# Two-layer block: gated recurrence, convolution, two attentions, modulated feed-forward networks

A Trainium2 kernel in Tile, and a series of changes to it. Each change is traced through the code, then its result is given.

The kernel runs as a sequence of strips, each a product of 256 tokens with up to 512 weight columns, split into units, mostly of four k-tiles. Weights and activations are split into a high and a low F32R part, and TensorE sums the products into the PSUM tags mm0 and mm1, two slots each. Each strip's `evac` or staged `each` reads the sums with VectorE and ScalarE, and follow-up work such as transposes, splits and modulation runs in Python generators that `advance` steps once each. SBUF pools are opened and released as the phases change, so a later pool takes the bytes of an earlier one. Instructions keep the order in which the code issues them, the framework derives the waits from each tile's accesses in that order, and hooks such as `need_mix` and `settle` step generators until their output has been issued.

## The inputs

The reference program's inputs, by name, type and shape:

~~~text
x: float32 [1, 256, 2048]
attn_norm_w: float32 [1, 2048]
w_in: float32 [1, 2048, 8192]
lb_fwd: float32 [1, 1024]
lb_bwd: float32 [1, 1024]
hgrn_norm_w: float32 [1, 1024]
conv_w: float32 [1, 3, 1024]
w_out: float32 [1, 2048, 2048]
ffn_norm_w: float32 [1, 2048]
w_gate_up: float32 [1, 2048, 11264]
w_down: float32 [1, 5632, 2048]
final_norm_w: float32 [2048]
c_2: float32 [1, 2048]
positions_2: int32 [1, 256]
w_ada_2: float32 [1, 2048, 12288]
b_ada_2: float32 [1, 12288]
g_norm1_2: float32 [1, 2048]
g_norm2_2: float32 [1, 2048]
w_in_2: float32 [1, 2048, 8256]
g_q_latent_2: float32 [1, 512]
g_kv_latent_2: float32 [1, 512]
w_uq_2: float32 [1, 512, 1536]
w_ukv_2: float32 [1, 512, 2048]
g_q_head_2: float32 [1, 192]
g_k_head_2: float32 [1, 192]
w_proj_mla_2: float32 [1, 1024, 2048]
w_proj_sb_2: float32 [1, 1024, 2048]
w_out_2: float32 [1, 2048, 2048]
w_ffn_in_2: float32 [1, 2048, 11264]
w_ffn_out_2: float32 [1, 5632, 2048]
~~~

## The kernel

This version passes the check below. Parts that the changes do not touch are left out, as marked.

~~~python
from collections import deque
import numpy as np
import concourse.bass as bass
import concourse.tile as tile
from concourse import mybir
F32 = mybir.dt.float32
F32R = mybir.dt.float32r
BF16 = mybir.dt.bfloat16
I32 = mybir.dt.int32
U8 = mybir.dt.uint8
AF = mybir.ActivationFunctionType
ALU = mybir.AluOpType
AX = mybir.AxisListType
PSUM = bass.MemoryType.PSUM
P = 128
D = 2048
NT = 2
NFF = 44
EPS = 1e-6
LEVELS = (64, 32, 16, 8, 4, 2, 1)
NEG = -1e30
TWO_PI = float(2 * np.pi)
VEC = {}
# ... lines 24 to 31 left out
NVEC = _n
CON = {}
# ... lines 34 to 37 left out
NCON = _n
def constants():
    i = np.arange(P)
    con = np.zeros((P, NCON), np.float32)
    def put(name, m):
        o, w = CON[name]
        con[:, o:o + w] = m
# ... lines 45 to 73 left out
def col(v):
    return np.asarray(v).reshape(-1, P).T
# ... lines 76 to 117 left out
class Strip:
    def __init__(self, srcs, kts, lhs, evac, pre=None, n=512, hooks=None, extra=None, each=None, norm=None):
        self.srcs, self.kts, self.lhs, self.evac, self.pre, self.n = srcs, kts, lhs, evac, pre, n
        self.hooks, self.extra, self.each, self.norm = hooks or {}, extra, each, norm
class Ada:
    def __init__(self, src, chunk, k):
        self.src, self.chunk, self.k = src, chunk, k
class Half:
    pass
class Build:
    AHEAD = 3
    TAIL = 4
    NRAW = 4
    NSPLIT = 4
    def __init__(self, tc, a, out, dbg=None, stop=None):
        self.tc, self.nc, self.a, self.out = tc, tc.nc, a, out
        self.dbg, self.stop = dbg or {}, stop
        self.gens, self.open, self.ada_gens = [], [], []
        self.uid = 0
        self.table = None
    def nm(self, s):
        self.uid += 1
        return f"{s}_{self.uid}"
    def dump(self, name, ap):
        if name in self.dbg:
            self.nc.sync.dma_start(self.dbg[name], ap)
    def pool(self, name, bufs=1, side=None, space=None):
        kw = {}
        if space is not None:
            kw["space"] = space
        else:
            kw["side"] = side or "left"
            kw["reuse_waits"] = "tile"
        p = self.tc.alloc_tile_pool(name=name, bufs=bufs, **kw)
        self.open.append(p)
        return p
    def release(self, p):
        self.open.remove(p)
        p.release()
    def t(self, pool, shape, tag, dt=F32, bufs=None):
        kw = {} if bufs is None else {"bufs": bufs}
        return pool.tile(list(shape), dt, tag=tag, name=self.nm(tag), **kw)
    def aux(self, shape=(P, 512)):
        return self.aux_pool.tile(list(shape), F32, tag="aux", name=self.nm("aux"))
    def spawn(self, gen):
        self.gens.append(gen)
        return gen
    def advance(self):
        for g in list(self.gens):
            try:
                next(g)
            except StopIteration:
                self.gens.remove(g)
    def finish(self, gen):
        while gen in self.gens:
            self.advance()
    def high(self, hi, src, scale=None):
        if scale is None:
            self.nc.scalar.copy(hi, src)
        else:
            self.act(hi, src, AF.Copy, scale=scale)
    def low(self, hi, lo, src, scale=None):
        nc = self.nc
        if scale is None:
            nc.vector.tensor_tensor(out=lo, in0=src, in1=hi.bitcast(F32), op=ALU.subtract)
        else:
            nc.vector.scalar_tensor_tensor(
                out=lo, in0=src, scalar=scale, in1=hi.bitcast(F32), op0=ALU.mult, op1=ALU.subtract)
    def split(self, *parts):
        for hi, lo, src, scale in parts:
            self.high(hi, src, scale)
        yield
        for hi, lo, src, scale in parts:
            self.low(hi, lo, src, scale)
# ... lines 192 to 251 left out
    def load(self):
        while self.loaded < len(self.items) and self.loaded < self.taken + self.NRAW:
            it = self.items[self.loaded]
            it.raw = self.wpool.tile([P, 1024], F32, tag="raw", name=self.nm("raw"), bufs=self.NRAW)
# ... lines 256 to 269 left out
    def convert_high(self):
# ... lines 271 to 279 left out
        hi = self.wpool.tile([P, 1024], F32R, tag="whi", name=self.nm("whi"), bufs=self.NSPLIT)
        lo = self.wpool.tile([P, 1024], F32R, tag="wlo", name=self.nm("wlo"), bufs=self.NSPLIT)
# ... lines 282 to 290 left out
    def convert_to(self, n):
        while self.done < min(len(self.halves), n):
            self.convert_high()
            self.convert_low()
    def open_sums(self, s):
        if s.pre is not None:
            s.pre()
        s.acc = [self.mm.tile([P, 512], F32, tag=f"mm{t}", name=self.nm("mm")) for t in range(NT)]
# ... lines 299 to 351 left out
    def boundary(self, at):
# ... lines 353 to 370 left out
        self.norm_low(1, 0)
        each = s.each(1, s.acc[1])
        next(each)
        self.convert_high()
        self.norm_high(2, 0)
        next(each)
        self.norm_low(2, 0)
        self.convert_low()
        next(each)
        self.convert_high()
        next(each)
        self.norm_high(3, 0)
        self.convert_low()
        self.norm_low(3, 0)
        for _ in each:
            pass
        s.evac(s.acc)
        self.products(s2, head, (0,))
# ... lines 389 to 394 left out
        self.norm_gen = self.spawn(self.norm_rest())
        for q in range(n):
            if q + 1 < n:
                self.norm_high(q + 1, 1)
                self.norm_low(q + 1, 1)
            self.products(s2, head[q:q + 1], (1,))
            self.convert_to(at + 2 * n + q + 1)
            self.advance()
    def evacuate(self, s):
        if s.each is None:
            s.evac(s.acc)
            return
        g = self.evac_gen(s)
        next(g)
        self.spawn(g)
    def evac_gen(self, s):
        each = [s.each(t, s.acc[t]) for t in range(NT)]
        for i, stages in enumerate((1, 2, 2)):
            if i:
                yield
            for _ in range(stages):
                for e in each:
                    next(e, None)
        s.evac(s.acc)
    def ada_unit(self, it):
        nc, e = self.nc, it.ada
        if e.k == 0:
            self.ada_acc = self.t(self.xpool, (P, 1024), "acc", bufs=2)
        acc = self.ada_acc
        c = self.cact[:, e.k:e.k + 1]
        if e.k == 0:
            nc.vector.tensor_scalar(out=acc, in0=it.raw, scalar1=c, scalar2=None, op0=ALU.mult)
        else:
            nc.vector.scalar_tensor_tensor(out=acc, in0=it.raw, scalar=c, in1=acc, op0=ALU.mult, op1=ALU.add)
        if e.k == 15:
            self.ada_gens.append(self.spawn(self.ada_end(e.chunk, acc, self.ada_gens[-1:])))
    def ada_end(self, half, acc, before):
        nc = self.nc
        chunk, o8 = half // 2, 8 * (half % 2)
        def put(j, v):
            if chunk in (2, 5):
                g = self.gts[chunk][:, (half % 2) * 1024 + j * 256:(half % 2) * 1024 + (j + 1) * 256]
                nc.vector.tensor_tensor(out=g, in0=g, in1=v, op=ALU.add)
                return
            v = v.rearrange("p (a b) -> p a b", b=P)
            nc.vector.tensor_tensor(out=v, in0=v, in1=self.ident.unsqueeze(1).to_broadcast([P, 2, P]), op=ALU.mult)
            dst = self.mod[chunk][:, o8 + 2 * j:o8 + 2 * j + 2]
            nc.vector.tensor_reduce(out=dst, in_=v, axis=AX.X, op=ALU.add)
        yield
        while any(g in self.gens for g in before):
            yield
        for j in range(4):
            while chunk in (2, 5) and chunk not in self.gts:
                yield
            a = acc[:, j * 256:(j + 1) * 256]
            hi, lo = [self.t(self.xpool, (P, 256), f"acc{i}", F32R) for i in range(2)]
            nc.scalar.copy(hi, a)
            if j:
                put(j - 1, v)
            yield
            nc.vector.tensor_tensor(out=lo, in0=a, in1=hi.bitcast(F32), op=ALU.subtract)
            yield
            v = self.aux((P, 256))
            nc.tensor.matmul(v, lhsT=self.ones_r, rhs=hi, start=True, stop=False)
            nc.tensor.matmul(v, lhsT=self.ones_r, rhs=lo, start=False, stop=True)
        yield
        put(3, v)
        if chunk in (0, 1, 3, 4):
            yield
            o = VEC["b_ada"][0] + 16 * chunk + o8
            dst = self.mod[chunk][:, o8:o8 + 8]
            nc.vector.tensor_tensor(out=dst, in0=self.vecs[:, o:o + 8], in1=dst, op=ALU.add)
            if chunk in (1, 4):
                nc.vector.scalar_tensor_tensor(
                    out=dst, in0=dst, scalar=1.0, in1=self.vec("g1" if chunk == 1 else "g2")[:, o8:o8 + 8],
                    op0=ALU.add, op1=ALU.mult)
    def setup(self):
        nc, a = self.nc, self.a
        L, R = "left", "right"
        self.mm = self.pool("mm", bufs=2, space=PSUM)
        self.aux_pool = self.pool("auxp", bufs=4, space=PSUM)
        self.const = self.pool("const")
        self.small = self.pool("small")
        self.wpool = self.pool("weights")
        c = self.const
        self.vecs = self.t(c, (P, NVEC), "vecs")
        self.ident = self.t(c, (P, P), "ident")
        self.ones = self.t(c, (P, P), "ones")
        self.mhalf = self.t(c, (P, 16), "mhalf")
        self.cact = self.t(c, (P, 16), "cact")
        self.r = self.t(c, (P, 2), "r_in")
        self.ss = self.t(c, (P, 2), "ss_in")
        self.r2 = self.t(c, (P, 2), "r_ffn")
        nc.vector.memset(self.ones, 1.0)
        nc.scalar.preload_act_table_set("natural_log_exp_and_others")
        self.table = "el"
        nc.vector.memset(self.mhalf, -0.5)
        self.one = self.ones[:, 0:1]
        self.mixfp = self.pool("mixed")
        self.mixf = self.t(self.mixfp, (P, 16, 256), "mixf")
        self.xtp = self.pool("xT")
        self.xT = [self.t(self.xtp, (P, 16, 256), f"xT{i}", F32R) for i in range(2)]
        self.p1 = self.pool("p1", side="right")
        p1 = self.p1
        self.dec = self.t(p1, (P, 2304), "dec", F32R)
        self.msk = self.t(p1, (P, 7 * P), "msk", U8)
        nc.sync.dma_start(self.vecs, a["vec"])
        kx = self.t(p1, (P, 2 * 7 * P), "Kx")
        qx = self.t(p1, (P, 2 * 7 * P), "Qx")
        st = [x[:, i * 512:(i + 1) * 512] for x in (kx, qx) for i in range(3)]
        st += [self.t(p1, (P, 2 * 448), "E", bufs=3)[:, :512] for _ in range(2)]
        self.xraw = st
        self.xpairs = deque()
        self.sq = self.t(p1, (P, 2, 512), "tok", bufs=2).rearrange("p a b -> p (a b)")[:, :512]
        self.spawn(self.setup2())
    def load_x(self, q):
        self.nc.sync.dma_start(self.xraw[q], self.a["xt"][:, q * 512:(q + 1) * 512])
        self.xpairs.append((q, self.xraw[q]))
    def split_x(self, q, raw):
        nc = self.nc
# ... lines 515 to 525 left out
    def setup2(self):
        nc, a = self.nc, self.a
        p1 = self.p1
        yield
        nc.sync.dma_start(self.ident, a["con"][:, :P])
        for _ in range(5):
            yield
# ... lines 533 to 565 left out
    def layer1_tiles(self):
        p1 = self.p1
        self.g = [[self.t(p1, (P, 2, 512), f"g{d}{i}", F32R) for i in range(2)] for d in range(2)]
    def evac_fz(self, d, hf):
        def evac(acc):
            nc, p1 = self.nc, self.p1
            z = self.t(p1, (P, 2, 512), "z")
            for t in range(NT):
                nc.vector.tensor_scalar(out=z[:, t], in0=acc[t], scalar1=self.r[:, t:t + 1], scalar2=None, op0=ALU.mult)
            if hf == 0:
                self.spawn(self.gate_bound_cols(d))
            self.kfree[(d, hf)] = self.spawn(self.fz_gen(d, hf, z))
# ... lines 578 to 645 left out
        def evac(acc):
            if hf == 0:
                self.act(self.cact, self.vec("c"), AF.Silu)
            q = self.t(self.p1, (P, 2, 512), "tok", bufs=2)
            for t in range(NT):
                self.act(q[:, t], acc[t], AF.Silu, scale=self.r[:, t:t + 1])
            self.qfree[hf] = self.spawn(self.q_gen(hf, q))
# ... lines 653 to 662 left out
        def evac(acc):
            if hf == 1:
                self.finish(self.hg[0])
            self.v = self.t(self.p1, (P, 2, 512), "v")
            for t in range(NT):
                self.act(self.v[:, t], acc[t], AF.Copy, scale=self.r[:, t:t + 1])
            self.hg[hf] = self.spawn(self.hgrn(hf))
        return evac
    def evac_gate(self, hf):
        def evac(acc):
            self.sg[hf] = self.t(self.p1, (P, 2, 512), "sg")
            for t in range(NT):
                self.act(self.sg[hf][:, t], acc[t], AF.Silu, scale=self.r[:, t:t + 1])
        return evac
    def evac_c(self, hf):
        def evac(acc):
            self.cu = self.t(self.p1, (P, 2, 512), "tok", bufs=2)
            for t in range(NT):
                self.act(self.cu[:, t], acc[t], AF.Copy, scale=self.r[:, t:t + 1])
        return evac
    def evac_h(self, hf):
        def evac(acc):
            u = self.cu
            for t in range(NT):
                self.nc.vector.scalar_tensor_tensor(
                    out=u[:, t], in0=acc[t], scalar=self.r[:, t:t + 1], in1=u[:, t], op0=ALU.mult, op1=ALU.mult)
            self.yc[hf] = u.rearrange("p a b -> p (a b)").rearrange("p (a b) -> p a b", a=4)
            self.conv[hf] = self.spawn(self.conv_gen(hf, u, self.yc[hf]))
# ... lines 691 to 706 left out
    def evac_b(self, hf):
        def evac(acc):
            b = self.t(self.p1, (P, 2, 512), "tok", bufs=2)
            for t in range(NT):
                self.act(b[:, t], acc[t], AF.Copy, scale=self.r[:, t:t + 1])
            self.bgen[hf] = self.spawn(self.b_gen(hf, b, self.yc[hf]))
        return evac
    def b_gen(self, hf, b, y):
        nc = self.nc
        yield
        ps = self.transposes(b)
        yield
        for a in range(2):
            k = 8 + 4 * hf + 2 * a
            nc.vector.tensor_tensor(out=self.mixf[:, k:k + 2], in0=y[:, 2 * a:2 * a + 2], in1=ps[a], op=ALU.mult)
        if hf == 0:
            while any(self.kfree[(d, 1)] in self.gens for d in range(2)):
                yield
            yield from self.mix_first_gen()
    def hgrn(self, hf):
        nc, p1 = self.nc, self.p1
        while any(g in self.gens for g in (self.kfree[(0, hf)], self.kfree[(1, hf)], self.qfree[hf])):
            yield
        two = lambda ap, h: ap.rearrange("p a (b two i) -> p a b two i", two=2, i=h)
        groups = [(d, side) for d in range(2) for side in range(2)]
        A, B = (0, 1, 2, 3), (4, 5, 6)
        todo = {}
        def at(step, f, *args):
            todo.setdefault(step, []).append((f, args))
        class Pair:
            pass
        def open_pair(c):
            c.pt = self.t(p1, (P, 2, 2, P), "pt")
# ... lines 740 to 743 left out
        def decays(c, it, d, side, t):
            m = self.dec[:, (2 * d + side) * 448:(2 * d + side + 1) * 448]
            it["pd"] = []
            for h in c.heads:
                pd = self.aux()
                for part in range(2):
                    nc.tensor.matmul(pd[:, :448], lhsT=self.g[d][part][:, t, h * P:(h + 1) * P], rhs=m,
                                     start=part == 0, stop=part == 1)
                it["pd"].append(pd)
        def exps(c, it):
            it["e"] = self.t(p1, (P, 2, 448), "E", bufs=3)
            for hh in range(2):
                self.act(it["e"][:, hh], it["pd"][hh][:, :448], AF.Exp)
        def products(c, it, box, d, side, t):
            if "x" not in box:
                box["x"] = [self.t(p1, (P, 2, 7, P), n) for n in ("Kx", "Qx")]
            x = box["x"][side]
            half = 1 - d if side else d
            src = self.qT if side else self.kT[d]
            ts = slice(t * P, (t + 1) * P)
            for lv, h in enumerate(LEVELS):
                nc.vector.tensor_tensor(
                    out=two(x[:, :, lv], h)[:, :, :, half],
                    in0=it["e"][:, :, lv * 64:(lv + 1) * 64].rearrange("p a (b i) -> p a b i", i=h),
                    in1=two(src[:, c.hs, ts], h)[:, :, :, half], op=ALU.mult)
        def decays128(c, it, t):
            it["pd"] = pd = self.aux((P, 2, 2, P))
# ... lines 771 to 845 left out
    def hgrn_tail(self, hf, pr, heads, pt, po):
# ... lines 847 to 864 left out
        self.rstd(rs, ss, P, 4)
        while self.sg[hf] is None:
            yield
        yield
        for t in range(NT):
            for hh, h in enumerate(heads):
                i = 2 * t + hh
                c = slice(hh * P, (hh + 1) * P)
# ... lines 873 to 877 left out
        yield
        for hh, h in enumerate(heads):
            k = 4 * hf + h
            self.act(self.mixf[:, k], ps[:, hh], AF.Copy, scale=self.vec("hgrn_norm", k))
    def layer1_strips(self):
        a = self.a
        lhs = lambda k, t: (self.xT[0][:, k, t * P:(t + 1) * P], self.xT[1][:, k, t * P:(t + 1) * P])
        order = [("fz0", 0), ("fz1", 0), ("q", 0), ("v", 0), ("gate", 0), ("c", 0), ("h", 0)]
        order += [("fz0", 1), ("fz1", 1), ("q", 1), ("v", 1), ("b", 0), ("gate", 1), ("c", 1), ("h", 1), ("b", 1)]
        cols = {"q": 0, "fz0": 2, "fz1": 4, "v": 6, "gate": 8, "b": 10, "c": 12, "h": 14}
        kts = [[4 * u + j for j in range(4)] for u in range(4)]
        res = []
        for name, hf in order:
            if name[:2] == "fz":
                ev = self.evac_fz(int(name[2]), hf)
            else:
                ev = getattr(self, "evac_" + name)(hf)
            s = cols[name] + hf
            res.append(Strip([a["w_in"][s, u] for u in range(4)], kts, lhs, ev))
        return res
    @staticmethod
    def kts(n):
        return [[4 * u + j for j in range(4)] for u in range(n // 4)]
    @staticmethod
    def operand(pair):
        return lambda k, t: (pair[0][:, k, t * P:(t + 1) * P], pair[1][:, k, t * P:(t + 1) * P])
    def product(self, w, s, kt, name, evac, **kw):
        lhs = self.lhs_down if name == "down" else lambda k, t: self.operand(getattr(self, name))(k, t)
        return Strip([self.a[w][s, u] for u in range(kt // 4)], self.kts(kt), lhs, evac, **kw)
    def lhs_down(self, k, t):
        return tuple(f[k // 4][:, k % 4, t * P:(t + 1) * P] for f in self.fT)
    def strips_w_out(self):
        order = [2, 0, 1, 3]
        res = []
        for j in range(4):
            hooks = {1: lambda: self.need_mix(2), 2: lambda: self.need_mix(4), 3: self.end_hgrn} if j == 0 else {}
            res.append(Strip(
                [self.a["w_out"][j, u] for u in order], [self.kts(16)[u] for u in order],
                self.lhs_mix if j else self.lhs_mix0, self.evac_w_out(j), hooks=hooks, pre=self.pre_w_out if j == 0 else None,
                extra=self.a["xtok"].rearrange("p (t n) -> p t n", t=2)[:, :, j * 512:(j + 1) * 512]))
        return res
    def lhs_mix(self, k, t):
        return self.operand(self.mix)(k, t)
    def lhs_mix0(self, k, t):
        return self.operand(self.mix_first)(k - 8, t) if 8 <= k < 12 else self.lhs_mix(k, t)
    def mix_first_gen(self):
        self.mix_first = [self.t(self.p1, (P, 2, 512), n, F32R).rearrange("p a b -> p (a b)").rearrange(
            "p (a b) -> p a b", a=4) for n in ("ga", "gez")]
        for k in (0, 2):
            yield
            yield from self.split((self.mix_first[0][:, k:k + 2], self.mix_first[1][:, k:k + 2], self.mixf[:, 8 + k:10 + k], None))
    def pre_w_out(self):
        self.release(self.xtp)
        self.mixp = self.pool("mixsplit")
        self.mix = [self.t(self.mixp, (P, 16, 256), f"mix{i}", F32R) for i in range(2)]
        self.mixgen = self.spawn(self.mix_gen())
    def mix_gen(self):
        last = None
        self.mix_done = 0
        def low():
            if last is not None:
                self.low(*last)
                self.mix_done += 1
        for k in (0, 2, 4, 6, 12, 14, 8, 10, None):
            while k is not None and not self.mix_there(k):
                low()
                last = None
                yield
            part = None
            if k is not None:
                part = (self.mix[0][:, k:k + 2], self.mix[1][:, k:k + 2], self.mixf[:, k:k + 2])
                self.high(part[0], part[2])
            low()
            last = part
            yield
    def mix_there(self, k):
        if k >= 12:
            return 1 in self.bgen and self.bgen[1] not in self.gens
        if k in (4, 6):
            pr = (k - 4) // 2
            return (1, pr) in self.tails and self.tails[(1, pr)] not in self.gens
        return True
    def need_mix(self, n):
        while self.mix_done < n:
            self.advance()
    def end_hgrn(self):
        self.need_mix(8)
        while self.gens:
            self.advance()
        self.dump("mixf", self.mixf.rearrange("p a b -> p (a b)"))
        self.release(self.p1)
        self.xpool = self.pool("x", side="right")
        self.X = self.t(self.xpool, (P, 2, D), "X")
        self.ones_r = self.t(self.xpool, (P, P), "ones_r", F32R)
        self.nc.vector.tensor_copy(self.ones_r, self.ones)
        self.mod = {k: self.t(self.xpool, (P, 16), f"mod{k}") for k in (0, 1, 3, 4)}
        self.hpool = self.pool("h", side="right")
        self.hT = [self.t(self.hpool, (P, 16, 256), f"hT{i}", F32R) for i in range(2)]
        self.ssp = self.t(self.xpool, (P, 2, 4), "ssp")
    def evac_w_out(self, j):
        def evac(acc):
            nc = self.nc
            cs = slice(j * 512, (j + 1) * 512)
            strip = self.w_out_strips[j]
            res = strip.raw[:, :1024].rearrange("p (t n) -> p t n", t=2)
            for t in range(NT):
                nc.vector.tensor_tensor(out=self.X[:, t, cs], in0=res[:, t], in1=acc[t], op=ALU.add)
            for t in range(NT):
                self.act(acc[t], self.X[:, t, cs], AF.Square, accum_out=self.ssp[:, t, j:j + 1])
            self.spawn(self.w_out_gen(j))
        return evac
    def w_out_gen(self, j):
        nc = self.nc
        if j == 3:
            ss = self.t(self.small, (P, 2), "ss1")
            nc.vector.tensor_reduce(out=ss, in_=self.ssp, axis=AX.X, op=ALU.add)
            self.rstd(self.r2, ss, D, 2)
        yield
        ps = self.transposes(self.X[:, :, j * 512:(j + 1) * 512])
        yield
        yield from self.split(*[(self.hT[0][:, k], self.hT[1][:, k], ps[k % 4 // 2][:, k % 2], self.vec("ffn_norm", k))
                                for k in range(4 * j, 4 * j + 4)])
    def strips_ffn(self, w_gu, w_down, r, evac_down, each_down, pre, pre_down):
        res = []
        for i in range(11):
            res.append(self.product(w_gu, i, 16, "hT", self.evac_ffn_gate(r), pre=pre if i == 0 else None))
            res.append(self.product(w_gu, 11 + i, 16, "hT", self.evac_ffn_up(r, i)))
        for j in range(4):
            res.append(self.product(w_down, j, NFF, "down", evac_down(j), pre=pre_down if j == 0 else None,
                                    each=each_down(j), norm=0 if j == 3 and r is not None else None,
                                    hooks={10: self.settle} if j == 0 else {}))
        return res
    def settle(self):
        while any(g not in self.ada_gens for g in self.gens):
            self.advance()
    def ffn_tiles(self, side="left"):
        self.fpool = self.pool("ffn", side=side)
        self.fT = [[self.t(self.fpool, (P, 4, 256), f"fT{i}{u}", F32R) for u in range(NFF // 4)] for i in range(2)]
    def evac_ffn_gate(self, r):
        def evac(acc):
            if r is None:
                self.finish(self.f2start)
            self.act_g = self.t(self.fpool, (P, 2, 512), "fg", bufs=2)
            for t in range(NT):
                kw = {} if r is None else {"scale": self.r2[:, t:t + 1]}
                self.act(self.act_g[:, t], acc[t], AF.Silu, **kw)
        return evac
    def evac_ffn_up(self, r, i):
        def evac(acc):
            nc, g = self.nc, self.act_g
            for t in range(NT):
                if r is None:
                    nc.vector.tensor_tensor(out=g[:, t], in0=acc[t], in1=g[:, t], op=ALU.mult)
                else:
                    nc.vector.scalar_tensor_tensor(out=g[:, t], in0=acc[t], scalar=self.r2[:, t:t + 1], in1=g[:, t],
                                                   op0=ALU.mult, op1=ALU.mult)
            self.spawn(self.ffn_gen(i, g))
        return evac
    def ffn_gen(self, i, g):
        yield
        ps = self.transposes(g)
        yield
        yield from self.split(*[(self.fT[0][i][:, k:k + 2], self.fT[1][i][:, k:k + 2], ps[k // 2], None) for k in (0, 2)])
    def pre_ffn1(self):
        self.release(self.mixp)
# ... lines 1043 to 1089 left out
    def each_down1(self, j):
        def each(t, acc):
            nc = self.nc
            cs = slice(j * 512, (j + 1) * 512)
            x = self.X[:, t, cs]
            nc.vector.tensor_tensor(out=x, in0=x, in1=acc, op=ALU.add)
            yield
            self.act(acc, x, AF.Square, accum_out=self.ssp[:, t, j:j + 1])
            yield
            nc.vector.tensor_tensor(out=x, in0=x, in1=self.fn[:, cs], op=ALU.mult)
            yield
            self.act(acc, x, AF.Square, accum_out=self.ssq[:, t, j:j + 1])
            yield
            if j == 3:
                b = self.base[:, t:t + 1]
                nc.vector.scalar_tensor_tensor(out=b, in0=self.ssp[:, t, 3:4], scalar=EPS / D, in1=b, op0=ALU.mult, op1=ALU.add)
                nc.vector.scalar_tensor_tensor(out=b, in0=self.ssq[:, t, 3:4], scalar=1.0 / D, in1=b, op0=ALU.mult, op1=ALU.add)
                nc.gpsimd.tensor_tensor(out=self.R[:, t:t + 1], in0=b, in1=self.mhalf[:, :1], op=ALU.pow)
                self.diag(t)
# ... lines 1109 to 1115 left out
    def evac_down1(self, j):
        def evac(acc):
            nc = self.nc
            if j == 2:
                self.norm_tiles()
                s = self.t(self.apool, (P, 2), "base2")
                nc.vector.tensor_reduce(out=s, in_=self.ssp[:, :, :3], axis=AX.X, op=ALU.add)
                nc.vector.tensor_reduce(out=self.base, in_=self.ssq[:, :, :3], axis=AX.X, op=ALU.add)
                nc.vector.tensor_scalar(out=s, in0=s, scalar1=EPS / D, scalar2=EPS * EPS, op0=ALU.mult, op1=ALU.add)
                nc.vector.scalar_tensor_tensor(out=self.base, in0=self.base, scalar=1.0 / D, in1=s, op0=ALU.mult, op1=ALU.add)
            self.achunk = 1
            if j < 3:
                self.spawn(self.to_a_gen(j, 1))
        return evac
    def to_a_gen(self, j, chunk):
        yield
        ps = self.transposes(self.X[:, :, j * 512:(j + 1) * 512])
        yield
        for i in range(4):
            k = 4 * j + i
            self.act(self.A[:, k], ps[i // 2][:, i % 2], AF.Copy, scale=self.mod[chunk][:, k:k + 1])
    def norm_start(self, chunk):
        self.norm_gen = None
        self.rbp = self.aux()
# ... lines 1140 to 1241 left out
        def evac(acc):
            if i == 0:
                while self.mlain is None:
                    self.advance()
            tok = self.t(self.mlain, (P, 2, 512), "qtok", bufs=2)
            ss = self.t(self.mlain, (P, 2), "latss", bufs=2)
            for t in range(NT):
                self.nc.scalar.copy(tok[:, t], acc[t])
                self.act(acc[t], tok[:, t], AF.Square, accum_out=ss[:, t:t + 1])
            self.spawn(self.latent_gen(i, tok, ss))
# ... lines 1252 to 1295 left out
        def evac(acc):
            tok = self.nope[(i, hf)] = self.t(self.mlain, (P, 2, 512), "qtok", bufs=2)
            for t in range(NT):
                self.act(tok[:, t], acc[t], AF.Copy, scale=self.rlat[i][:, t:t + 1])
            sq = self.t(self.mlain, (P, 2, 512), "sq")
            self.spawn(self.sums_gen(tok, sq, self.hss[i][:, :, 4 * hf:4 * hf + 4], 4))
            if i == 1 and hf == 1:
                self.spawn(self.kheads_gen())
# ... lines 1304 to 1387 left out
    def evac_va(self, hf):
        def evac(acc):
            for t in range(NT):
                self.act(self.va[:, t, hf * 512:(hf + 1) * 512], acc[t], AF.Copy, scale=self.rlat[1][:, t:t + 1])
        return evac
    def pipeline(self, n, stages):
        for i in range(2 * n + len(stages) - 2):
            for s in range(len(stages) - 1, -1, -1):
# ... lines 1396 to 1398 left out
    def mla_gen(self):
        nc, m = self.nc, self.mlat
        scale = 192 ** -0.5
        S, PP, PS, PT, Y, MX, SM = {}, {}, {}, {}, {}, {}, {}
# ... lines 1403 to 1428 left out
        def turn(h):
            ps = PS[h] = self.aux()
            for q in range(3):
                nc.tensor.transpose(ps[:, q * P:(q + 1) * P], PP[h][:, q * P:(q + 1) * P], self.ident)
        def keep(h):
            pt = PT[h] = self.t(m, (P, 384), "PT", bufs=2)
# ... lines 1435 to 1447 left out
        def low(h):
            if h % 2:
                self.low(self.ya[0][:, h - 1:h + 1], self.ya[1][:, h - 1:h + 1], Y[h // 2])
        yield from self.pipeline(8, [scores, maxima, exps, norms, turn, keep, values, high, low])
    def evac_sb(self, dst, hf, scale):
        def evac(acc):
            tok = self.t(self.tokp, (P, 2, 512), "sbt")
            for t in range(NT):
                self.nc.scalar.copy(tok[:, t], acc[t])
            self.spawn(self.sb_gen(getattr(self, dst), hf, scale, tok))
        return evac
    def sb_gen(self, dst, hf, scale, tok):
        yield
        ps = self.transposes(tok)
        yield
        for a in range(2):
            k = 4 * hf + 2 * a
            if scale is None:
                self.nc.vector.tensor_copy(dst[:, k:k + 2], ps[a])
            else:
                self.nc.vector.tensor_scalar(out=dst[:, k:k + 2], in0=ps[a], scalar1=scale, scalar2=None, op0=ALU.mult)
    def evac_vs(self, hf):
        def evac(acc):
            for t in range(NT):
                self.nc.scalar.copy(self.vs[:, t, hf * 512:(hf + 1) * 512], acc[t])
        return evac
    def pre_gates(self):
        self.settle()
        assert self.mla_done
        self.release(self.tokp)
        self.ybp = self.pool("yb")
        self.yb = [self.t(self.ybp, (P, 8, 256), f"yb{i}", F32R) for i in range(2)]
        self.mp = self.pool("merge")
        self.m = self.t(self.mp, (P, 2, D), "m")
        self.sbt = self.pool("sbtmp", side="right")
        self.sbgen = self.spawn(self.stick_gen())
    def stick_gen(self):
        nc, m = self.nc, self.sbt
        Z, AZ, NL, LB, TL, Y = {}, {}, {}, {}, {}, {}
# ... lines 1487 to 1506 left out
        def low(h):
            self.low(*NL[h], AZ[h])
# ... lines 1509 to 1531 left out
        def out_low(h):
            if h % 2:
                self.low(self.yb[0][:, h - 1:h + 1], self.yb[1][:, h - 1:h + 1], Y[h // 2])
        yield from self.pipeline(8, [scores, logs, parts, high, low, tails, weights, exps, values, out_high, out_low])
    def evac_gate_a(self, j):
        def evac(acc):
            self.sig = self.t(self.mp, (P, 2, 512), "sig")
            if j >= 4:
                for t in range(NT):
                    self.act(self.sig[:, t], acc[t], AF.Sigmoid)
                return
            for t in range(NT):
                self.act(self.sig[:, t], acc[t], AF.Exp, scale=-1.0)
            self.spawn(self.sigmoid_gen(self.sig))
# ... lines 1546 to 1550 left out
        yield
        for t in range(NT):
            self.act(s[:, t], s[:, t], AF.Exp, scale=-1.0)
    def evac_pm(self, j):
        def evac(acc):
            for t in range(NT):
                self.nc.vector.tensor_tensor(out=self.m[:, t, j * 512:(j + 1) * 512], in0=acc[t], in1=self.sig[:, t], op=ALU.mult)
        return evac
    def pre_gate_b(self):
        self.settle()
        self.release(self.sbt)
        self.release(self.sbp)
        self.gtp = self.pool("gt1", side="right")
        self.gt = self.gts[2] = self.t(self.gtp, (P, D), "gt1")
        self.nc.sync.dma_start(self.gt, self.a["bada"][:, 2 * D:3 * D].broadcast_to([P, D]))
        self.mTp = self.pool("mT", side="right")
        self.mT = [self.t(self.mTp, (P, 16, 256), f"mT{i}", F32R) for i in range(2)]
    def evac_ps(self, j):
        def evac(acc):
            nc, s = self.nc, self.sig
            for t in range(NT):
                m = self.m[:, t, j * 512:(j + 1) * 512]
                nc.vector.tensor_tensor(out=s[:, t], in0=acc[t], in1=s[:, t], op=ALU.mult)
                nc.vector.tensor_tensor(out=m, in0=m, in1=s[:, t], op=ALU.add)
            self.spawn(self.merge_gen(j))
        return evac
    def merge_gen(self, j):
        yield
        ps = self.transposes(self.m[:, :, j * 512:(j + 1) * 512])
        yield
        yield from self.split(*[(self.mT[0][:, k:k + 2], self.mT[1][:, k:k + 2], ps[k % 4 // 2], None)
                                for k in (4 * j, 4 * j + 2)])
    def open_out2(self):
        self.settle()
        for p in (self.mp, self.ybp, self.yap, self.hpool):
            self.release(p)
        self.hpool = self.pool("h3")
        self.h3 = [self.t(self.hpool, (P, 16, 256), f"hT3{i}", F32R) for i in range(2)]
        self.apool = self.pool("A2")
        self.A = self.t(self.apool, (P, 16, 256), "A2")
    def each_out2(self, j):
        def each(t, acc):
            nc = self.nc
            cs = slice(j * 512, (j + 1) * 512)
            tmp = self.t(self.apool, (P, 512), "otmp", bufs=2)
            x = self.X[:, t, cs]
            nc.vector.tensor_tensor(out=tmp, in0=acc, in1=self.gt[:, cs], op=ALU.mult)
            nc.vector.tensor_tensor(out=x, in0=x, in1=tmp, op=ALU.add)
            yield
            self.act(acc, x, AF.Square, accum_out=self.ssp[:, t, j:j + 1])
            yield
            yield
            yield
            if j == 3:
                b = self.base[:, t:t + 1]
                nc.vector.scalar_tensor_tensor(out=b, in0=self.ssp[:, t, 3:4], scalar=1.0 / D, in1=b, op0=ALU.mult, op1=ALU.add)
                nc.gpsimd.tensor_tensor(out=self.R[:, t:t + 1], in0=b, in1=self.mhalf[:, :1], op=ALU.pow)
                self.diag(t)
        return each
    def evac_out2(self, j):
        def evac(acc):
            nc = self.nc
            if j == 2:
                self.norm_tiles()
                nc.vector.tensor_reduce(out=self.base, in_=self.ssp[:, :, :3], axis=AX.X, op=ALU.add)
                nc.vector.tensor_scalar(out=self.base, in0=self.base, scalar1=1.0 / D, scalar2=EPS, op0=ALU.mult, op1=ALU.add)
            self.achunk = 4
            if j < 3:
                self.spawn(self.to_a_gen(j, 4))
# ... lines 1620 to 1625 left out
    def ffn2_start(self):
        while self.norm_gen is None or self.norm_gen in self.gens:
            yield
        self.release(self.apool)
# ... lines 1630 to 1635 left out
    def each_down2(self, j):
        def each(t, acc):
            nc = self.nc
            cs = slice(j * 512, (j + 1) * 512)
            o = self.t(self.fpool, (P, 2, 512), "fg", bufs=2)[:, 0]
            nc.vector.tensor_tensor(out=o, in0=acc, in1=self.gt[:, cs], op=ALU.mult)
            nc.vector.tensor_tensor(out=o, in0=o, in1=self.X[:, t, cs], op=ALU.add)
            nc.sync.dma_start(self.out[t * P:(t + 1) * P, cs], o)
            yield
        return each
    def evac_down2(self, j):
        return lambda acc: None
    def strips_attention(self):
# ... lines 1649 to 1659 left out
        for hf in range(2):
            res.append(pr("w_in2", 2 + hf, 16, "hT", self.evac_sb("qsT", hf, scale)))
        res += [pr("w_ukv", hf, 4, "lat1", self.evac_nope(1, hf)) for hf in range(2)]
        res += [pr("w_ukv", 2 + hf, 4, "lat1", self.evac_va(hf)) for hf in range(2)]
        for hf in range(2):
            res.append(pr("w_in2", 4 + hf, 16, "hT", self.evac_sb("ksT", hf, None)))
        for hf in range(2):
            res.append(pr("w_in2", 6 + hf, 16, "hT", self.evac_vs(hf)))
        for j in range(4):
            res.append(pr("w_in2", 8 + j, 16, "hT", self.evac_gate_a(j), pre=self.pre_gates if j == 0 else None))
            res.append(pr("w_pm", j, 8, "ya", self.evac_pm(j)))
        for j in range(4):
            res.append(pr("w_in2", 12 + j, 16, "hT", self.evac_gate_a(4 + j), pre=self.pre_gate_b if j == 0 else None))
            res.append(pr("w_ps", j, 8, "yb", self.evac_ps(j)))
        for j in range(4):
            res.append(pr("w_out2", j, 16, "mT", self.evac_out2(j), each=self.each_out2(j), norm=3 if j == 3 else None,
                          hooks={3: self.open_out2} if j == 0 else {}))
        return res
    def build(self):
        self.kfree, self.qfree, self.hg, self.sg = {}, {}, {}, [None, None]
        self.conv, self.bgen, self.lbc, self.nope, self.yc = {}, {}, {}, {}, {}
        self.hg_free, self.tails = {0: False, 1: False}, {}
        self.mla_done, self.gts, self.mlain = False, {}, None
        with self.tc.manual_schedule():
            self.body()
            for p in reversed(list(self.open)):
                self.release(p)
    def body(self):
        strips = self.layer1_strips()
        n0 = sum(len(s.srcs) for s in strips)
        self.w_out_strips = self.strips_w_out()
        strips += self.w_out_strips
        strips += self.strips_ffn("w_gu", "w_down", True, self.evac_down1, self.each_down1, self.pre_ffn1, self.pre_down1)
        n1 = sum(len(s.srcs) for s in strips)
        strips += self.strips_attention()
        n2 = sum(len(s.srcs) for s in strips)
        strips += self.strips_ffn("w_gu2", "w_down2", None, self.evac_down2, self.each_down2, self.pre_ffn2, self.pre_down2)
        ada = []
        def spread(chunks, lo, hi):
            e = [(2 * c + i, k) for c in chunks for i in range(2) for k in range(16)]
            for i, (c, k) in enumerate(e):
                ada.append((lo + (hi - lo) * i // len(e), Ada(self.a["w_ada"][c, k], c, k)))
        spread((1, 0), n0 + 8, n1 - 44)
        spread((3,), n1 - 40, n1 - 6)
        spread((4, 2), n1 + 24, n2 - 18)
        spread((5,), n2 + 8, n2 + 86)
        self.plan(strips, ada)
        self.setup()
        self.layer1_tiles()
        p1 = self.p1
        self.qT = self.t(p1, (P, 4, 256), "qT")
        self.kT = [self.t(p1, (P, 4, 256), f"kT{d}") for d in range(2)]
        self.run()
_OUTS = [((256, 2048), "float32")]
def kernel(**inputs):
    import concourse.bacc as bacc
    from concourse.bass_utils import run_bass_kernel_spmd
    nc = bacc.Bacc("TRN2", target_bir_lowering=False, num_devices=1)
    arrays, aps = {}, {}
    for name, v in layout(inputs).items():
        v = np.ascontiguousarray(v)
        arrays[f"in_{name}"] = v
        aps[name] = nc.dram_tensor(f"in_{name}", v.shape, mybir.dt.from_np(v.dtype), kind="ExternalInput").ap()
    out = nc.dram_tensor("out_0", (256, D), F32, kind="ExternalOutput").ap()
# ... lines 1724 to 1728 left out
~~~

## The check

Each version is built for the chip and then run in the instruction-level simulator with its race detector on. The run must end, and the outputs must be finite and agree with the reference within bounds. A version can fail by a data race (a PSUM bank conflict among them), a semaphore race, a deadlock, NaN or inf, wrong values, a read of memory that it has not written, or a refusal by the build. The simulator fills memory that was never written with NaN and refuses most reads of bytes that still belong to an earlier tile. Tile gives a tile its slot at its first write; tiles of one tag take their slots in the order in which the code first writes them, while other ready work may be reordered; a deadlock over slots is found when the kernel is built.

## Change 1, to the kernel above

~~~diff
--- before.py
+++ after.py
@@ -930,7 +930,10 @@
         self.release(self.xtp)
         self.mixp = self.pool("mixsplit")
         self.mix = [self.t(self.mixp, (P, 16, 256), f"mix{i}", F32R) for i in range(2)]
-        self.mixgen = self.spawn(self.mix_gen())
+        g = self.mix_gen()
+        for _ in range(3):
+            next(g)
+        self.mixgen = self.spawn(g)
     def mix_gen(self):
         last = None
         self.mix_done = 0
@@ -938,7 +941,7 @@
             if last is not None:
                 self.low(*last)
                 self.mix_done += 1
-        for k in (0, 2, 4, 6, 12, 14, 8, 10, None):
+        for k in (8, 10, 0, 2, 12, 14, 4, 6, None):
             while k is not None and not self.mix_there(k):
                 low()
                 last = None
~~~

The change has pre_w_out step mix_gen three times before spawning it, and has mix_gen split the pairs of mixf starting with 8 and 10 instead of 0 and 2. Two things are to be checked: whether the mixf pairs taken by the three early steps are already written, and whether need_mix(2) and need_mix(4) cover the mix pairs that lhs_mix0 reads next.

The three `next(g)` calls issue high(8); then high(10) with low(8); then high(0) with low(10). Columns 8 to 11 of `mixf` come from `b_gen(0)`, spawned four strips before w_out, and unit 0 already needs a split of them through `mix_first`. Columns 0 and 1 come from a `hgrn_tail` of the first half, whose `hg[0]` is finished in `evac_v(1)`, five strips before w_out. The early reads have their writers, and they leave `mix_done` at 2.

`order` is still `[2, 0, 1, 3]`. Unit 1 reads k 0 to 3 behind `need_mix(2)`, which returns at once: 8 and 10 already satisfy it. Unit 2 reads k 4 to 7 behind `need_mix(4)`, which 8, 10, 0 and 2 satisfy at the fifth step. Pairs 4 and 6 now stand seventh and eighth, behind 12 and 14, which `mix_there` holds until `bgen[1]` has ended. So unit 2's products name `mix0` columns that no `high` has written. `mixsplit` is opened after `self.release(self.xtp)` with tiles of the same shape, so those bytes are still xT0's. A chip would multiply stale activations.

Verdict: it reads memory that it has not written, or goes out of bounds.

Result: the version read memory that it had not written, or went out of bounds.

~~~text
RuntimeError: Attempt to read data for sbuf tensor mix0_738_3951 (id: 567) accessed memory that's potentially conflicting with
  - xT0_10_90 (line 159, 
~~~

## Change 2, to the kernel above

~~~diff
--- before.py
+++ after.py
@@ -401,20 +401,10 @@
             self.convert_to(at + 2 * n + q + 1)
             self.advance()
     def evacuate(self, s):
-        if s.each is None:
-            s.evac(s.acc)
-            return
-        g = self.evac_gen(s)
-        next(g)
-        self.spawn(g)
-    def evac_gen(self, s):
-        each = [s.each(t, s.acc[t]) for t in range(NT)]
-        for i, stages in enumerate((1, 2, 2)):
-            if i:
-                yield
-            for _ in range(stages):
-                for e in each:
-                    next(e, None)
+        if s.each is not None:
+            for t in range(NT):
+                for _ in s.each(t, s.acc[t]):
+                    pass
         s.evac(s.acc)
     def ada_unit(self, it):
         nc, e = self.nc, it.ada
@@ -486,8 +476,6 @@
         self.ss = self.t(c, (P, 2), "ss_in")
         self.r2 = self.t(c, (P, 2), "r_ffn")
         nc.vector.memset(self.ones, 1.0)
-        nc.scalar.preload_act_table_set("natural_log_exp_and_others")
-        self.table = "el"
         nc.vector.memset(self.mhalf, -0.5)
         self.one = self.ones[:, 0:1]
         self.mixfp = self.pool("mixed")
@@ -719,10 +707,6 @@
         for a in range(2):
             k = 8 + 4 * hf + 2 * a
             nc.vector.tensor_tensor(out=self.mixf[:, k:k + 2], in0=y[:, 2 * a:2 * a + 2], in1=ps[a], op=ALU.mult)
-        if hf == 0:
-            while any(self.kfree[(d, 1)] in self.gens for d in range(2)):
-                yield
-            yield from self.mix_first_gen()
     def hgrn(self, hf):
         nc, p1 = self.nc, self.p1
         while any(g in self.gens for g in (self.kfree[(0, hf)], self.kfree[(1, hf)], self.qfree[hf])):
@@ -907,30 +891,23 @@
     def lhs_down(self, k, t):
         return tuple(f[k // 4][:, k % 4, t * P:(t + 1) * P] for f in self.fT)
     def strips_w_out(self):
-        order = [2, 0, 1, 3]
+        order = [2, 0, 3, 1]
         res = []
         for j in range(4):
-            hooks = {1: lambda: self.need_mix(2), 2: lambda: self.need_mix(4), 3: self.end_hgrn} if j == 0 else {}
+            hooks = {1: lambda: self.need_mix(4), 2: lambda: self.need_mix(6), 3: self.end_hgrn} if j == 0 else {}
             res.append(Strip(
                 [self.a["w_out"][j, u] for u in order], [self.kts(16)[u] for u in order],
-                self.lhs_mix if j else self.lhs_mix0, self.evac_w_out(j), hooks=hooks, pre=self.pre_w_out if j == 0 else None,
+                lambda k, t: self.operand(self.mix)(k, t), self.evac_w_out(j), hooks=hooks, pre=self.pre_w_out if j == 0 else None,
                 extra=self.a["xtok"].rearrange("p (t n) -> p t n", t=2)[:, :, j * 512:(j + 1) * 512]))
         return res
-    def lhs_mix(self, k, t):
-        return self.operand(self.mix)(k, t)
-    def lhs_mix0(self, k, t):
-        return self.operand(self.mix_first)(k - 8, t) if 8 <= k < 12 else self.lhs_mix(k, t)
-    def mix_first_gen(self):
-        self.mix_first = [self.t(self.p1, (P, 2, 512), n, F32R).rearrange("p a b -> p (a b)").rearrange(
-            "p (a b) -> p a b", a=4) for n in ("ga", "gez")]
-        for k in (0, 2):
-            yield
-            yield from self.split((self.mix_first[0][:, k:k + 2], self.mix_first[1][:, k:k + 2], self.mixf[:, 8 + k:10 + k], None))
     def pre_w_out(self):
         self.release(self.xtp)
         self.mixp = self.pool("mixsplit")
         self.mix = [self.t(self.mixp, (P, 16, 256), f"mix{i}", F32R) for i in range(2)]
-        self.mixgen = self.spawn(self.mix_gen())
+        g = self.mix_gen()
+        for _ in range(3):
+            next(g)
+        self.mixgen = self.spawn(g)
     def mix_gen(self):
         last = None
         self.mix_done = 0
@@ -938,7 +915,7 @@
             if last is not None:
                 self.low(*last)
                 self.mix_done += 1
-        for k in (0, 2, 4, 6, 12, 14, 8, 10, None):
+        for k in (8, 10, 0, 2, 12, 14, 4, 6, None):
             while k is not None and not self.mix_there(k):
                 low()
                 last = None
~~~

The change runs every stage of each inside evacuate, drops the activation-table preload and mix_first, and reorders the w_out units, their need_mix counts and mix_gen, which now starts with three early steps. Two things are to be checked: whether each w_out unit's mix pairs are split before its products, and whether the stages issued back to back keep acc, ssp and otmp correctly ordered.

Unit 0 of the first w_out strip reads k 8 to 11 of `self.mix`. `open_sums` calls `pre_w_out` before any product, and its three steps issue high(8); high(10) and low(8); high(0) and low(10). Pairs 8 and 10 are whole and `mix_done` is 2. Unit 1 reads k 0 to 3 behind `need_mix(4)`: 8, 10, 0, 2. With `order = [2, 0, 3, 1]`, unit 2 reads 12 to 15 behind `need_mix(6)`, which adds 12 and 14, and unit 3 reads 4 to 7 behind `need_mix(8)` in `end_hgrn`. Every unit is covered, and the weights follow the same `order`. The dropped preload writes no tile; the Trainium skill's page on ScalarE activation LUTs states that the compiler back end puts a table load before every activation that needs one.

The first stage was already issued inside `evacuate`; the later ones move earlier, with all of t = 0 ahead of t = 1. `otmp` is written and last read within that first stage, so its two slots free in order. In `each_down1` and `each_out2`, `acc` is read, then overwritten by Square, which fills `ssp[:, t, j]`; waits follow that code order. `s.evac` comes after all stages, so at j == 2 `ssp[:, :, :3]` is fully written and no generator still holds `acc`.

Verdict: it passes the check.

Result: the version passed the check.

## Change 3, on top of change 2

This one passes the check and is taken as given; a later change starts from it.

~~~diff
--- before.py
+++ after.py
@@ -132,7 +132,7 @@
     def __init__(self, tc, a, out, dbg=None, stop=None):
         self.tc, self.nc, self.a, self.out = tc, tc.nc, a, out
         self.dbg, self.stop = dbg or {}, stop
-        self.gens, self.open, self.ada_gens = [], [], []
+        self.gens, self.open = [], []
         self.uid = 0
         self.table = None
     def nm(self, s):
@@ -417,38 +417,32 @@
         else:
             nc.vector.scalar_tensor_tensor(out=acc, in0=it.raw, scalar=c, in1=acc, op0=ALU.mult, op1=ALU.add)
         if e.k == 15:
-            self.ada_gens.append(self.spawn(self.ada_end(e.chunk, acc, self.ada_gens[-1:])))
-    def ada_end(self, half, acc, before):
+            self.spawn(self.ada_end(e.chunk, acc))
+    def ada_end(self, half, acc):
         nc = self.nc
         chunk, o8 = half // 2, 8 * (half % 2)
-        def put(j, v):
-            if chunk in (2, 5):
-                g = self.gts[chunk][:, (half % 2) * 1024 + j * 256:(half % 2) * 1024 + (j + 1) * 256]
-                nc.vector.tensor_tensor(out=g, in0=g, in1=v, op=ALU.add)
-                return
-            v = v.rearrange("p (a b) -> p a b", b=P)
-            nc.vector.tensor_tensor(out=v, in0=v, in1=self.ident.unsqueeze(1).to_broadcast([P, 2, P]), op=ALU.mult)
-            dst = self.mod[chunk][:, o8 + 2 * j:o8 + 2 * j + 2]
-            nc.vector.tensor_reduce(out=dst, in_=v, axis=AX.X, op=ALU.add)
-        yield
-        while any(g in self.gens for g in before):
-            yield
+        yield
         for j in range(4):
             while chunk in (2, 5) and chunk not in self.gts:
                 yield
             a = acc[:, j * 256:(j + 1) * 256]
             hi, lo = [self.t(self.xpool, (P, 256), f"acc{i}", F32R) for i in range(2)]
             nc.scalar.copy(hi, a)
-            if j:
-                put(j - 1, v)
             yield
             nc.vector.tensor_tensor(out=lo, in0=a, in1=hi.bitcast(F32), op=ALU.subtract)
             yield
             v = self.aux((P, 256))
             nc.tensor.matmul(v, lhsT=self.ones_r, rhs=hi, start=True, stop=False)
             nc.tensor.matmul(v, lhsT=self.ones_r, rhs=lo, start=False, stop=True)
-        yield
-        put(3, v)
+            yield
+            if chunk in (2, 5):
+                g = self.gts[chunk][:, (half % 2) * 1024 + j * 256:(half % 2) * 1024 + (j + 1) * 256]
+                nc.vector.tensor_tensor(out=g, in0=g, in1=v, op=ALU.add)
+            else:
+                v = v.rearrange("p (a b) -> p a b", b=P)
+                nc.vector.tensor_tensor(out=v, in0=v, in1=self.ident.unsqueeze(1).to_broadcast([P, 2, P]), op=ALU.mult)
+                dst = self.mod[chunk][:, o8 + 2 * j:o8 + 2 * j + 2]
+                nc.vector.tensor_reduce(out=dst, in_=v, axis=AX.X, op=ALU.add)
         if chunk in (0, 1, 3, 4):
             yield
             o = VEC["b_ada"][0] + 16 * chunk + o8
@@ -982,10 +976,10 @@
         for j in range(4):
             res.append(self.product(w_down, j, NFF, "down", evac_down(j), pre=pre_down if j == 0 else None,
                                     each=each_down(j), norm=0 if j == 3 and r is not None else None,
-                                    hooks={10: self.settle} if j == 0 else {}))
+                                    hooks={10: self.end_gens} if j == 0 else {}))
         return res
-    def settle(self):
-        while any(g not in self.ada_gens for g in self.gens):
+    def end_gens(self):
+        while self.gens:
             self.advance()
     def ffn_tiles(self, side="left"):
         self.fpool = self.pool("ffn", side=side)
@@ -1449,7 +1443,8 @@
                 self.nc.scalar.copy(self.vs[:, t, hf * 512:(hf + 1) * 512], acc[t])
         return evac
     def pre_gates(self):
-        self.settle()
+        while self.gens:
+            self.advance()
         assert self.mla_done
         self.release(self.tokp)
         self.ybp = self.pool("yb")
@@ -1534,7 +1529,8 @@
                 self.nc.vector.tensor_tensor(out=self.m[:, t, j * 512:(j + 1) * 512], in0=acc[t], in1=self.sig[:, t], op=ALU.mult)
         return evac
     def pre_gate_b(self):
-        self.settle()
+        while self.gens:
+            self.advance()
         self.release(self.sbt)
         self.release(self.sbp)
         self.gtp = self.pool("gt1", side="right")
@@ -1558,7 +1554,7 @@
         yield from self.split(*[(self.mT[0][:, k:k + 2], self.mT[1][:, k:k + 2], ps[k % 4 // 2], None)
                                 for k in (4 * j, 4 * j + 2)])
     def open_out2(self):
-        self.settle()
+        self.end_gens()
         for p in (self.mp, self.ybp, self.yap, self.hpool):
             self.release(p)
         self.hpool = self.pool("h3")
@@ -1676,10 +1672,10 @@
             e = [(2 * c + i, k) for c in chunks for i in range(2) for k in range(16)]
             for i, (c, k) in enumerate(e):
                 ada.append((lo + (hi - lo) * i // len(e), Ada(self.a["w_ada"][c, k], c, k)))
-        spread((1, 0), n0 + 8, n1 - 44)
+        spread((1, 0), n0 + 8, n1 - 40)
         spread((3,), n1 - 40, n1 - 6)
         spread((4, 2), n1 + 24, n2 - 18)
-        spread((5,), n2 + 8, n2 + 86)
+        spread((5,), n2 + 8, n2 + 98)
         self.plan(strips, ada)
         self.setup()
         self.layer1_tiles()
~~~

## Change 4, on top of change 2

~~~diff
--- before.py
+++ after.py
@@ -439,8 +439,6 @@
             a = acc[:, j * 256:(j + 1) * 256]
             hi, lo = [self.t(self.xpool, (P, 256), f"acc{i}", F32R) for i in range(2)]
             nc.scalar.copy(hi, a)
-            if j:
-                put(j - 1, v)
             yield
             nc.vector.tensor_tensor(out=lo, in0=a, in1=hi.bitcast(F32), op=ALU.subtract)
             yield
~~~

The change removes the call put(j - 1, v) from the loop of ada_end, leaving put(3, v) after the loop. Two things are to be checked: whether all eight columns of self.mod[chunk] from o8 are written before the b_ada addition reads them, and whether all four 256-column pieces of each half of self.gts[chunk] receive their v.

After the edit `put(3, v)` is the only call of `put`. For j = 3 its `tensor_reduce` writes `self.mod[chunk][:, o8 + 6:o8 + 8]`, two columns. The sums v for j = 0, 1 and 2 go into aux and nobody reads them. The first half to end comes from `spread((1, 0), n0 + 8, ...)`: half 2, so chunk 1 with o8 = 0. Its ending runs `nc.vector.tensor_tensor(out=dst, in0=self.vecs[:, o:o + 8], in1=dst, op=ALU.add)` with dst spanning columns 0 to 7. Only columns 6 and 7 have a writer.

`mod1` lies in `xpool`, opened on the right side in `end_hgrn` just after `self.release(self.p1)`, and it is not cleared. Columns 0 to 5 are therefore bytes of a p1 tile, and the addition reads them. A chip would carry that stale data into the modulation.

In `self.gts[chunk]` each half gets v only in its columns 768 to 1023; three pieces keep the bare bias. That second fault gives wrong values, but chunks 4 and 2 are spread from `n1 + 24` on, long after chunk 1.

Verdict: it reads memory that it has not written, or goes out of bounds.

Result: the version read memory that it had not written, or went out of bounds.

~~~text
RuntimeError: Attempt to read data for sbuf tensor mod1_764_4095 (id: 589) accessed memory that's potentially conflicting with
  - x1281_581_3105 (line 159, 
~~~

## Change 5, on top of change 3

~~~diff
--- before.py
+++ after.py
@@ -898,10 +898,7 @@
         self.release(self.xtp)
         self.mixp = self.pool("mixsplit")
         self.mix = [self.t(self.mixp, (P, 16, 256), f"mix{i}", F32R) for i in range(2)]
-        g = self.mix_gen()
-        for _ in range(3):
-            next(g)
-        self.mixgen = self.spawn(g)
+        self.mixgen = self.spawn(self.mix_gen())
     def mix_gen(self):
         last = None
         self.mix_done = 0
@@ -909,7 +906,7 @@
             if last is not None:
                 self.low(*last)
                 self.mix_done += 1
-        for k in (8, 10, 0, 2, 12, 14, 4, 6, None):
+        for k in (0, 2, 4, 6, 12, 14, 8, 10, None):
             while k is not None and not self.mix_there(k):
                 low()
                 last = None
~~~

The change spawns mix_gen without the three early steps and has it split pairs 0, 2, 4, 6, 12, 14, 8, 10 in that order. Two things are to be checked: whether pairs 8 and 10 of self.mix are written before the first w_out unit reads them, and whether need_mix(4) and need_mix(6) cover the pairs that the second and third units read.

`strips_w_out` keeps `order = [2, 0, 3, 1]`, so unit 0 multiplies k 8 to 11, and its operand is `self.operand(self.mix)(k, t)`. The hooks stand at units 1, 2 and 3; unit 0 has none. What comes before it is `pre_w_out`, called by `open_sums`, which now releases `xtp`, allocates `self.mix` and spawns `mix_gen`, no more; `spawn` appends to `self.gens` and runs no step. In the new order 8 and 10 are the seventh and eighth pairs, behind 12 and 14, which `mix_there` holds until `bgen[1]` has ended.

Unit 0's matmuls are thus issued on columns 8 to 11 of `mix0` before any `high` for them exists, and no wait can be derived for a write that comes later in the code. `mixsplit` follows `self.release(self.xtp)` with tiles of the same shape, so `mix0` covers bytes that still belong to xT0. A chip would multiply old activations.

The later counts do fit: `need_mix(4)` covers 0, 2, 4 and 6 for unit 1's k 0 to 3, and `need_mix(6)` adds 12 and 14 for unit 2. Unit 0 is the one left open.

Verdict: it reads memory that it has not written, or goes out of bounds.

Result: the version read memory that it had not written, or went out of bounds.

~~~text
RuntimeError: Attempt to read data for sbuf tensor mix0_736_3945 (id: 565) accessed memory that's potentially conflicting with
  - xT0_10_89 (line 159, 
~~~
